# A change to a kernel

A Trainium2 kernel in Tile. Each change is traced through the code before it is run; then its result is given, and at the end why.

## The inputs

From the reference program:

~~~python
D_MODEL = 1024
BATCH = 1
SEQ = 1024
DEPTH = 1
DEC_BATCH = 1
DEC_SEQ = 4096
PAST_LEN = 128
HEAD_DIM = 64
N_HEADS = 8
KV_HEADS = 2
GROUP = N_HEADS // KV_HEADS
D_ATTN = N_HEADS * HEAD_DIM
D_KV = KV_HEADS * HEAD_DIM
D_CONV = D_MODEL // 2
CONV_GROUPS = 8
D_MIX = D_ATTN + D_CONV
WINDOW = 128
BLOCK = 128
KEY_SPAN = BLOCK + 2 * WINDOW
CONV_K = 31
CONV_PAD = (CONV_K - 1) // 2
PROJ_WIDTH = D_ATTN + 2 * D_KV + D_ATTN + 2 * D_CONV + D_CONV
SPLITS = (D_ATTN, D_ATTN + D_KV, D_ATTN + 2 * D_KV, 2 * D_ATTN + 2 * D_KV,
          2 * D_ATTN + 2 * D_KV + 2 * D_CONV)
EPS = 1e-6
NEG = -1e30
kernel_name = "hymba_swa_conformer_encoder"
_drawn_inputs = setup_inputs
def setup_inputs(seed: int = 0) -> dict:
    key = jax.random.key(seed)
    ks = jax.random.split(key, 12)
    f32 = jnp.float32
    x_prompt = jax.random.normal(ks[0], (BATCH, SEQ, D_MODEL), f32)
    x_sample = jax.random.normal(ks[1], (DEC_BATCH, DEC_SEQ, D_MODEL), f32)
    norm_g = 1.0 + 0.02 * jax.random.normal(ks[2], (DEPTH, D_MODEL), f32)
    w_in = jax.random.normal(ks[3], (DEPTH, D_MODEL, PROJ_WIDTH), f32) * D_MODEL ** -0.5
    attn_sink = 0.5 * jax.random.normal(ks[4], (DEPTH, N_HEADS), f32)
    dw_w = jax.random.normal(ks[5], (DEPTH, CONV_K, D_CONV), f32) * CONV_K ** -0.5
    dw_b = 0.02 * jax.random.normal(ks[6], (DEPTH, D_CONV), f32)
    conv_ln_g = 1.0 + 0.02 * jax.random.normal(ks[7], (DEPTH, D_CONV), f32)
    conv_ln_b = 0.02 * jax.random.normal(ks[8], (DEPTH, D_CONV), f32)
    w_out = jax.random.normal(ks[9], (DEPTH, D_MIX, D_MODEL), f32) * D_MIX ** -0.5
    final_g = 1.0 + 0.02 * jax.random.normal(ks[10], (D_MODEL,), f32)
    return {"x_prompt": x_prompt, "x_sample": x_sample, "norm_g": norm_g, "w_in": w_in,
            "attn_sink": attn_sink, "dw_w": dw_w, "dw_b": dw_b, "conv_ln_g": conv_ln_g,
            "conv_ln_b": conv_ln_b, "w_out": w_out, "final_g": final_g}
def setup_inputs(seed=0):
    import zlib
    import numpy as np
    out = dict(_drawn_inputs(seed))
    spreads = {}
    factors = {'norm_g': 6.787,
     'attn_sink': 8.0,
     'dw_b': 18.662,
     'conv_ln_g': 34.932,
     'conv_ln_b': 35.617,
     'final_g': 8.497}
    for name, (base, spread) in spreads.items():
        noise = np.random.default_rng([zlib.crc32(name.encode()), seed]).standard_normal(out[name].shape)
        drawn = base * np.exp(spread * noise) if base else spread * noise
        out[name] = __import__('jax').numpy.asarray(drawn.astype(out[name].dtype))
    for name, factor in factors.items():
        out[name] = (out[name] * factor).astype(out[name].dtype)
    return out
~~~

## The kernel

This version passes the check below. Parts that the changes do not touch are left out, as marked.

~~~python
import math
from contextlib import ExitStack
import concourse.bass as bass
import concourse.tile as tile
from concourse import mybir
from concourse._compat import with_exitstack
from concourse.masks import make_identity
F16 = mybir.dt.float16
F32 = mybir.dt.float32
F32R = mybir.dt.float32r
I32 = mybir.dt.int32
AF = mybir.ActivationFunctionType
ALU = mybir.AluOpType
AX = mybir.AxisListType
P = 128
D = 1024
KD = D // P
H = 8
DH = 64
G = 512
# ... lines 21 to 26 stand in the diff
EPS = 1e-6
XSCALE = 2.0 ** 8
VSCALE = 2.0 ** -17
GAMMA = 2.0 ** 35
PSCALE = 2.0 ** 14
MSCALE = 2.0 ** -45
LNMAX = 23.0
NT_A = 10
# ... lines 35 to 37 left out
class Buf:
    def __init__(self, tag, make, t=None):
        self.tag, self.make, self.t = tag, make, t
        self.state, self.left, self.last, self.live = {}, 0, 0.0, make is None
class Op:
    __slots__ = ("eng", "cost", "fn", "prio", "seq", "ndep", "succ", "ready", "start", "end", "alloc", "bufs", "add")
class Plan:
    LAT = {"PE": 0.0, "ACT": 90.0, "DVE": 70.0, "POOL": 60.0, "SP": 0.0}
    CROSS = 200.0
    DRAIN = 200.0
    NEAR = 30.0
    def __init__(self, tc):
        self.tc, self.ops, self.seq, self.shift = tc, [], 0, 0.0
        self.free = {e: 0.0 for e in self.LAT}
        self.dma = 0.0
        self.slots, self.queue = {}, {}
    def buf(self, pool, shape, dtype, tag, bufs):
# ... lines 55 to 57 left out
        if tag not in self.slots:
            self.slots[tag], self.queue[tag] = [0.0] * bufs, []
# ... lines 60 to 66 left out
    def op(self, eng, cost, fn, r=(), w=(), add=False):
        o = Op()
        o.add = add
        self.seq += 1
        o.eng, o.cost, o.fn, o.seq, o.prio = eng, cost, fn, self.seq, self.seq + self.shift
        o.succ, o.ready, o.end, o.start, o.alloc, o.bufs = [], 0.0, None, None, [], []
        deps = set()
        for items, write in ((r, False), (w, True)):
            for it in items:
                b, key = it if isinstance(it, tuple) else (it, None)
                if b.make and not b.state:
                    self.queue[b.tag].append(b)
                for k, (wr, rd) in b.state.items():
                    if key is None or k is None or k == key:
                        if wr is not None:
                            deps.add(wr)
                        if write:
                            deps.update(rd)
                if write:
                    if key is None:
                        b.state = {None: (o, [])}
                    else:
                        b.state[key] = (o, [])
                else:
                    b.state.setdefault(key, (None, []))[1].append(o)
                if b not in o.bufs:
                    o.bufs.append(b)
                    b.left += 1
        deps.discard(o)
        o.ndep = 0
        for d in deps:
            if d.end is None:
                d.succ.append(o)
                o.ndep += 1
            else:
                o.ready = max(o.ready, self._arrive(d, o))
        self.ops.append(o)
        return o
    def _arrive(self, d, o):
        if d.eng == o.eng:
            return d.end + self.LAT[d.eng]
        return d.end + self.CROSS + (self.DRAIN if d.eng == "PE" else 0.0)
    def _avail(self, o):
        t, taken = o.ready, {}
        for b in o.bufs:
            if b.live:
                continue
            s, n = self.slots[b.tag], taken.get(b.tag, 0)
            if len(s) <= n or self.queue[b.tag][n] is not b:
# ... lines 116 to 119 left out
    def flush(self):
        cand = {e: [o for o in self.ops if o.eng == e and o.ndep == 0] for e in self.free}
        left, order = len(self.ops), []
        while left:
            best = None
            for e, c in cand.items():
                f = self.free[e]
                for o in c:
# ... lines 128 to 131 left out
                    if best is None or k[0] < best[0][0] or (k[0] == best[0][0] and e == best[2].eng and k[1] < best[0][1]):
                        best = (k, s, o)
            if best is None:
                raise RuntimeError(f"the plan has no instruction that can start: {[(e, o.seq, [b.tag for b in o.alloc]) for e, c in cand.items() for o in c][:20]}")
            _, s, o = best
            cand[o.eng].remove(o)
            left -= 1
            o.start = s
            if o.add:
                self.free["POOL"] = s + 1200.0
                self.dma = max(self.dma, s + 1500.0) + o.cost
                o.end = self.dma + 3000.0
            elif o.eng == "SP":
                self.free["SP"] = s + 60.0
                self.dma = max(self.dma, s + 1200.0) + o.cost
                o.end = self.dma + 1700.0
            else:
                self.free[o.eng] = o.end = s + o.cost
            for b in o.bufs:
                if not b.live:
                    b.live = True
                    o.alloc.append(b)
                    self.slots[b.tag].remove(min(self.slots[b.tag]))
                    self.queue[b.tag].pop(0)
            for b in o.bufs:
# ... lines 157 to 163 stand in the diff
                if n.ndep == 0:
                    cand[n.eng].append(n)
            order.append(o)
        with self.tc.manual_schedule():
# ... lines 168 to 179 left out
def hymba_kernel(ctx, tc, x_p, x_s, w_in, norm_g, sink, dw_w, vecs, w_out, final_g, dist, y_p, y_s):
    nc = tc.nc
    V, S, T, GP = nc.vector, nc.scalar, nc.tensor, nc.gpsimd
    PSUM = bass.MemoryType.PSUM
    pl = Plan(tc)
    seqs = [(x_p, y_p, x_p.shape[0]), (x_s, y_s, x_s.shape[0])]
    groups = []
    for si, (_, _, L) in enumerate(seqs):
        for g in range(L // G):
            groups.append((si, g, L // G))
    NG = len(groups)
    def pool(stack, name, side="left", space=None):
        kw = {} if space is None else {"space": space}
        return stack.enter_context(tc.tile_pool(name=name, bufs=1, side=side, reuse_waits="tile", **kw))
# ... lines 194 to 200 left out
    def dma(dst, src, nbytes, r, w):
        pl.op("SP", nbytes / 326.0, lambda: nc.sync.dma_start(dst(), src()), r=r, w=w)
    def dma_add(dst, src, nbytes, r, w):
        pl.op("POOL", nbytes / 180.0, lambda: nc.gpsimd.dma_start(dst(), src(), accum_op=ALU.add), r=r, w=w, add=True)
# ... lines 205 to 210 left out
    ng = perm([P, KD], F32, "ng")
# ... lines 212 to 217 left out
    rsc_b = perm([P, KD], F32, "rsc")
    wmx_b = perm([P, KD], F32, "wmx")
# ... lines 220 to 226 left out
    pat = pool(st_a, "pat", side="right")
    psA = pool(st_a, "psA", side="right", space=PSUM)
    def small(pl_pool, n, tag, bufs=4, dt=F32, p=P):
        return pl.buf(pl_pool, [p, n], dt, tag, bufs)
    def rsqrt(sp, dst, v, pre, eng="POOL"):
        en, cost = (GP, 340 if pre == "x" else 900) if eng == "POOL" else (V, 80)
        yi = small(sp, 1, "rs_" + pre + "i", 2, I32)
        pl.op(eng, cost, lambda: en.tensor_scalar(yi.t, v.t.bitcast(I32), -0.5, 1597463007.0, ALU.mult, ALU.add), [v], [yi])
        cur, view = yi, (lambda b: b.t.bitcast(F32))
        for it in range(3):
            a, b = small(sp, 1, "rs_" + pre + "a", 2), small(sp, 1, "rs_" + pre + "b", 2)
            y = dst if it == 2 else small(sp, 1, "rs_" + pre + "y", 2)
            def step(cur=cur, view=view, a=a, b=b, y=y):
                pl.op(eng, cost + 80, lambda: en.tensor_scalar(a.t, view(cur), view(cur), v.t, ALU.mult, ALU.mult), [cur, v], [a])
                pl.op(eng, cost - 20, lambda: en.tensor_scalar(b.t, a.t, -0.5, 1.5, ALU.mult, ALU.add), [a], [b])
                pl.op(eng, cost, lambda: en.tensor_scalar(y.t, view(cur), b.t, None, ALU.mult), [cur, b], [y])
            step()
            cur, view = y, (lambda b: b.t)
    def rsqrt_neg(sp, dst, v, eng):
        en, cost = (GP, 1100) if eng == "POOL" else (V, 105)
        yi = small(sp, 1, "rn_i", 2, I32)
        pl.op(eng, cost, lambda: en.tensor_scalar(yi.t, v.t.bitcast(I32), -0.5, 1597463007.0, ALU.mult, ALU.add), [v], [yi])
        cur, view = yi, (lambda b: b.t.bitcast(F32))
        for it, c in enumerate((-3.0, -12.0, -768.0)):
            a = small(sp, 1, "rn_a", 2)
            y = dst if it == 2 else small(sp, 1, "rn_y", 2)
            def step(cur=cur, view=view, a=a, y=y, c=c):
                pl.op(eng, cost, lambda: en.tensor_scalar(a.t, view(cur), view(cur), v.t, ALU.mult, ALU.mult), [cur, v], [a])
                pl.op(eng, cost, lambda: en.tensor_scalar(y.t, a.t, c, view(cur), ALU.add, ALU.mult), [cur, a], [y])
            step()
            cur, view = y, (lambda b: b.t)
    def load_w(c, early):
        if early:
            tag = ("pe", "sg", "pe", "sg", "pe", "qst", "pe", "qst", "pe", "qst")[c]
            w = pl.buf(pat, [P, KD, P], F32, tag, {"pe": 3, "sg": 2, "qst": 2}[tag])
        else:
            w = pl.buf(pxA, [P, KD, P], F32, "xb", 2)
        dma(lambda: w.t, lambda: w_in[c], 524288, [x16[0]] if 8 <= c < NT_A else [], [w])
        if c in (3, 5, 6, 7):
            def by_k():
                for k in range(KD):
                    S.activation(w.t[:, k], w.t[:, k], AF.Copy, scale=ng.t[:, k : k + 1])
            pl.op("ACT", 2340, by_k, [ng, w], [w])
            return w
# ... lines 271 to 277 stand in the diff
            pl.op("DVE", 1140, lambda w=w, i=i: V.tensor_reduce(mx.t[:, i : i + 1], w.t, AX.XY, ALU.max, apply_absolute_value=True), [w], [(mx, i)])
        if n > 1:
            mr = small(smx, 1, "w_mr", 1)
# ... lines 281 to 286 stand in the diff
        m1, e2 = small(smx, 1, "w_m1", 2, p=1), small(smx, 2, "w_e2", 2, p=1)
        def power():
            V.tensor_reduce(m1.t, pt.t[0:1, 0, :], AX.X, ALU.max)
            V.tensor_scalar(m1.t, m1.t, 1e-12 if c in (T_K, T_Q) else 1e-30, None, ALU.max)
            V.tensor_scalar(e2.t[:, 0:1].bitcast(I32), m1.t.bitcast(I32), 0x7F800000, None, ALU.bitwise_and)
            V.tensor_scalar(e2.t[:, 1:2].bitcast(I32), e2.t[:, 0:1].bitcast(I32), 0x7F800000, None, ALU.bitwise_xor)
        pl.op("DVE", 760, power, [pt], [m1, e2])
        pb = pl.buf(psA, [P, 4, P], F32, ptag, pn)
        pl.op("PE", 230, lambda: T.matmul(pb.t[:, 0, 0:2], ones, e2.t, start=True, stop=True), [e2], [pb])
        sg = small(smx, 1, "w_sg", 2)
        def scales():
            V.tensor_scalar(sg.t, pb.t[:, 0, 1:2], 2.0 ** 12, None, ALU.mult)
            V.tensor_scalar(ucol[:, c : c + 1], pb.t[:, 0, 0:1], 2.0 ** -13 / XSCALE, None, ALU.mult)
            if c >= T_G:
                V.tensor_scalar(ucolh[:, c : c + 1], pb.t[:, 0, 0:1], 2.0 ** -14 / XSCALE, None, ALU.mult)
        pl.op("DVE", 280, scales, [pb], [sg, (ucol_b, c), (ucolh_b, c)])
        return sg
    def split_early(c, w, sg):
        w16 = pl.buf(wtsA, [P, 2, KD, P], F16, f"wA{c}", 1)
# ... lines 306 to 314 stand in the diff
        pl.op("POOL", 2200, lambda: GP.tensor_tensor(w16.t[:, 1], w.t, w16.t[:, 0], ALU.subtract), [w, w16], [w16])
        wd = dbuf([P, 2 * KD * P], F16, f"wd{c}")
        dma(lambda: wd.t, lambda: w16.t.rearrange("p a k c -> p (a k c)"), 524288, [w16], [wd])
        return wd
    def row_scales():
        ga, ba, pw = small(smx, 4, "rs_ga", 1), small(smx, 4, "rs_ba", 1), small(smx, 4, "rs_pw", 1)
        c = NT_A + 8
        rsc, gsc = rsc_b.t, gsc_b.t
        pl.op("DVE", 105, lambda: V.scalar_tensor_tensor(ga.t, vec_sb[:, 1], -1.0, vec_sb[:, 1], ALU.mult, ALU.max), [vec_b], [ga])
        pl.op("DVE", 105, lambda: V.scalar_tensor_tensor(ba.t, vec_sb[:, 2], -1.0, vec_sb[:, 2], ALU.mult, ALU.max), [vec_b], [ba])
        pl.op("DVE", 105, lambda: V.scalar_tensor_tensor(ga.t, ga.t, LNMAX, ba.t, ALU.mult, ALU.add), [ga, ba], [ga])
        pl.op("DVE", 105, lambda: V.tensor_tensor(ga.t, ga.t, ucol[:, c : c + 4], ALU.mult), [ga] + [(ucol_b, c + i) for i in range(4)], [ga])
        pl.op("DVE", 105, lambda: V.tensor_scalar(ga.t, ga.t, 2.0 ** 31, 1e-30, ALU.mult, ALU.max), [ga], [ga])
        pl.op("DVE", 105, lambda: V.tensor_scalar(pw.t.bitcast(I32), ga.t.bitcast(I32), 0x7F800000, None, ALU.bitwise_and), [ga], [pw])
        pl.op("DVE", 105, lambda: V.tensor_scalar(gsc.bitcast(I32), pw.t.bitcast(I32), 0x7F800000, None, ALU.bitwise_xor), [pw], [gsc_b])
        pl.op("DVE", 105, lambda: V.tensor_scalar(gsc, gsc, 2.0 ** 13, None, ALU.mult), [gsc_b], [gsc_b])
        pl.op("DVE", 105, lambda: V.tensor_scalar(rsc[:, 4:8], pw.t, 2.0 ** -14, None, ALU.mult), [pw], [(rsc_b, 1)])
        pl.op("DVE", 105, lambda: V.tensor_scalar(rsc[:, 0:4], ucolh[:, T_G : T_G + 4], ucol[:, T_V : T_V + 1], 1.0 / (VSCALE * PSCALE * MSCALE), ALU.mult, ALU.mult), [(ucolh_b, T_G + i) for i in range(4)] + [(ucol_b, T_V)], [(rsc_b, 0)])
    def max_wout(k):
        w = pl.buf(pxA, [P, D], F32, "xb", 2)
        dma(lambda: w.t, lambda: w_out[:, k, :], 524288, [], [w])
        pl.op("DVE", 1130, lambda: V.tensor_reduce(wmx_b.t[:, k : k + 1], w.t, AX.X, ALU.max, apply_absolute_value=True), [w], [(wmx_b, k)])
    def scale_wout():
        mr = small(smx, 1, "w_mr", 1)
        pl.op("DVE", 105, lambda: V.tensor_tensor(wmx_b.t, wmx_b.t, rsc_b.t, ALU.mult), [wmx_b, rsc_b], [wmx_b])
        pl.op("DVE", 105, lambda: V.tensor_reduce(mr.t, wmx_b.t, AX.X, ALU.max), [wmx_b], [mr])
        pt, pb = (pl.buf(psA, [P, 4, P], F32, "s", 3) for _ in range(2))
        pl.op("PE", 110, lambda: T.transpose(pt.t[0:1, 0, :], mr.t[:, 0:1], ident), [mr], [pt])
        m1, e2 = small(smx, 1, "w_m1", 2, p=1), small(smx, 2, "w_e2", 2, p=1)
        pl.op("DVE", 210, lambda: V.tensor_reduce(m1.t, pt.t[0:1, 0, :], AX.X, ALU.max), [pt], [m1])
        pl.op("DVE", 105, lambda: V.tensor_scalar(m1.t, m1.t, 1e-30, None, ALU.max), [m1], [m1])
        pl.op("DVE", 105, lambda: V.tensor_scalar(e2.t[:, 0:1].bitcast(I32), m1.t.bitcast(I32), 0x7F800000, None, ALU.bitwise_and), [m1], [e2])
        pl.op("DVE", 105, lambda: V.tensor_scalar(e2.t[:, 1:2].bitcast(I32), e2.t[:, 0:1].bitcast(I32), 0x7F800000, None, ALU.bitwise_xor), [e2], [e2])
        pl.op("PE", 230, lambda: T.matmul(pb.t[:, 0, 0:2], ones, e2.t, start=True, stop=True), [e2], [pb])
        sg = small(smx, 1, "w_sg", 2)
        pl.op("DVE", 105, lambda: V.tensor_scalar(sg.t, pb.t[:, 0, 1:2], 2.0 ** 13, None, ALU.mult), [pb], [sg])
        pl.op("DVE", 105, lambda: V.tensor_scalar(inv_b.t, pb.t[:, 0, 0:1], 2.0 ** -14, None, ALU.mult), [pb], [inv_b])
        pl.op("DVE", 105, lambda: V.tensor_scalar(rsc_b.t, rsc_b.t, sg.t, None, ALU.mult), [rsc_b, sg], [rsc_b])
    def split_wout(k, after):
        w = pl.buf(pxA, [P, D], F32, "xb", 2)
        dma(lambda: w.t, lambda: w_out[:, k, :], 524288, [after], [w])
# ... lines 356 to 368 stand in the diff
    def new_x16(gi):
        return pl.buf(pxA, [P, 2, KD, G], F16, "x16", 2)
    def prep_x(gi, x16, b, after=()):
        si, g, _ = groups[gi]
# ... lines 373 to 375 left out
        dma(lambda: xb.t, lambda: src[row : row + P, :], 524288, list(after), [xb])
        xt = pl.buf(pxA, [P, 2, D], F16, "xt", 2)
        ms, v, rs = small(smx, 1, "ms", 2), small(smx, 1, "msv", 2), small(smx, 1, "xrs", 2)
        pl.op("ACT", c_act(1024) + 100, lambda: S.activation(xt.t[:, 1], xb.t, AF.Square, scale=1.0 / math.sqrt(D), accum_out=ms.t), [xb], [(xt, 1), ms])
        pl.op("POOL", 250, lambda: GP.tensor_scalar(v.t, ms.t, EPS, XSCALE ** -2, ALU.add, ALU.mult), [ms], [v])
        rsqrt(smx, rs, v, "x")
        split_x(x16, b, xb, xt, rs, lambda: rs.t)
        if b == NB - 1:
            store_x(gi, x16)
    def split_x(x16, b, xb, xt, rs, rv):
        pl.op("ACT", c_act(1024, 1), lambda: S.activation(xt.t[:, 0], xb.t, AF.Copy, scale=rv()), [xb, rs], [(xt, 0)])
        pl.op("DVE", c_dve(1024, 1), lambda: V.scalar_tensor_tensor(xt.t[:, 1], xb.t, rv(), xt.t[:, 0], ALU.mult, ALU.subtract), [xb, rs, (xt, 0)], [(xt, 1)])
        dma_t(lambda: x16.t[:, :, :, b * P : (b + 1) * P].rearrange("p a k t -> p (a k) t"), lambda: xt.t.rearrange("p a c -> p (a c)"), 524288, [xt], [(x16, b)])
    def store_x(gi, x16):
        xd = dbuf([P, 2 * KD * G], F16, f"xd{gi}")
        dma(lambda: xd.t, lambda: x16.t.rearrange("p a k t -> p (a k t)"), 2097152, [x16], [xd])
        xscr[gi] = xd
    def load_first(b):
        xb = pl.buf(pxA, [P, D], F32, "xb", 2) if b < 2 else pl.buf(pat, [P, D], F32, "kst", 2)
        dma(lambda: xb.t, lambda: seqs[0][0][b * P : (b + 1) * P, :], 524288, [], [xb])
        return xb
    def square_first(xbs):
        ms = [small(smx, 2, "ms4", 2) for _ in range(NB // 2)]
        for b, xb in enumerate(xbs):
            sq = pl.buf(pxA, [P, 2, D], F16, "xt", 2)
            m = ms[b // 2]
            pl.op("ACT", c_act(1024) + 190, lambda b=b, xb=xb, sq=sq, m=m: S.activation(sq.t[:, 1], xb.t, AF.Square, scale=1.0 / math.sqrt(D), accum_out=m.t[:, b % 2 : b % 2 + 1]), [xb], [sq, (m, b % 2)])
        return ms
    def prep_first(x16, xbs):
        for i, ms in enumerate(square_first(xbs)):
            v, a, rs = (small(smx, 2, t, 2) for t in ("v4", "a4", "rs4"))
            y = small(smx, 2, "y4", 2, I32)
            def chain(ms=ms, v=v, a=a, rs=rs, y=y):
                V.tensor_scalar(v.t, ms.t, EPS, XSCALE ** -2, ALU.add, ALU.mult)
                V.tensor_scalar(y.t, v.t.bitcast(I32), -0.5, 1597463007.0, ALU.mult, ALU.add)
                z = y.t.bitcast(F32)
                for it in range(3):
                    V.tensor_tensor(a.t, z, z, ALU.mult)
                    V.scalar_tensor_tensor(a.t, a.t, -0.5, v.t, ALU.mult, ALU.mult)
                    V.scalar_tensor_tensor(rs.t, a.t, 1.5, z, ALU.add, ALU.mult)
                    z = rs.t
            pl.op("DVE", 1900, chain, [ms], [v, a, rs, y])
            for b in (2 * i, 2 * i + 1):
                first_block(x16, b, xbs[b], rs, b % 2)
        store_x(0, x16)
    def first_block(x16, b, xb, rs, c):
        if b % 2 == 0:
            pl.op("DVE", c_dve2(1024, 1), lambda: V.tensor_scalar(xb.t, xb.t, rs.t[:, c : c + 1], None, ALU.mult), [xb, rs], [xb])
        else:
            pl.op("ACT", c_act(1024, 1), lambda: S.activation(xb.t, xb.t, AF.Copy, scale=rs.t[:, c : c + 1]), [xb, rs], [xb])
        for hf in range(2):
            def half(hf=hf):
                pt = pl.buf(psq, [P, G], F32, "mm", 4)
                pv = lambda: pt.t.rearrange("p (k t) -> p k t", k=4)
# ... lines 430 to 435 left out
                pl.op("DVE", c_dve(512), lambda: V.tensor_tensor(dst(1), pv(), dst(0), ALU.subtract), [pt, (x16, (b, hf, 0))], [(x16, (b, hf, 1))])
# ... lines 437 to 445 left out
    def group_proj(gi, x16, own, prev, t):
        si, g, _ = groups[gi]
        kst, vst, qst, sg = own["k"], own["v"], own["q"], own["sg"]
        ps = inproj(wA[t], x16)
# ... lines 450 to 460 left out
                    pl.op("DVE", 712, lambda: V.scalar_tensor_tensor(lo()[r], ps.t[r], VSCALE, hi()[r], ALU.mult, ALU.subtract), [ps, (kst, (kv, 0))], [(kst, (kv, 2))])
                    pl.op("DVE", 712, lambda: V.scalar_tensor_tensor(lo()[o], ps.t[r], VSCALE, hi()[r], ALU.mult, ALU.subtract), [ps, (kst, (kv, 0))], [(kst, (kv, 3))])
                one()
        elif t == T_V:
# ... lines 465 to 471 left out
            pv = lambda: pt.t.rearrange("p b (k d) -> p b k d", k=2)
            pl.op("ACT", c_act(512), lambda: S.activation(vst.t[:, :, 0], pv(), AF.Copy), [pt], [(vst, 0)])
            pl.op("DVE", c_dve(512), lambda: V.tensor_tensor(vst.t[:, :, 1], pv(), vst.t[:, :, 0], ALU.subtract), [pt, (vst, 0)], [(vst, 1)])
# ... lines 475 to 481 left out
                    pl.op("DVE", 715, lambda: V.scalar_tensor_tensor(qst.t[o, h, :], ps.t[r], qc, qst.t[r, h, :], ALU.mult, ALU.subtract), [ps, (qst, (h, 0))], [(qst, (h, 1))])
# ... lines 483 to 486 left out
            pl.op("DVE", c_dve(512), lambda: V.scalar_tensor_tensor(sg.t[:, j, :], sg.t[:, j, :], 1.0, ps.t, ALU.add, ALU.mult), [(sg, j), ps], [(sg, j)])
    def attention(gi, qb, cur, prev):
        si, g, n_g = groups[gi]
        ab = g * NB + qb
        last = n_g * NB - 1
# ... lines 492 to 499 left out
        for kv in range(2):
            def one(kv=kv):
# ... lines 502 to 506 left out
                for hh in range(4):
                    def score(hh=hh):
# ... lines 509 to 511 left out
                        def mm():
                            q = qst.t[:, h, qcols]
                            T.matmul(sv(), q, kst.t[:, 2 * kv, kc0 : kc0 + n], start=True, stop=False)
                            T.matmul(sv(), q, kst.t[:, 2 * kv + 1, kc0 : kc0 + n], start=False, stop=True)
                        pl.op("PE", n * 0.85, mm, [(qst, (h, 0)), (qst, (h, 1)), kst], [s])
                        pl.op("DVE", 198 + n / 0.96, lambda: V.tensor_tensor_reduce(
                            sc_(hh), sv(), dist_b.t[:, kv, d0 : d0 + n], gcol[:, hh : hh + 1],
                            sink_sb[:, h : h + 1], ALU.add, ALU.min, nm.t[:, hh : hh + 1],
                        ), [s, dist_b, sink_b, gcol_b], [(pe, hh + 2), (nm, hh)])
                    score()
                pl.op("DVE", 105, lambda: V.tensor_tensor(dl.t, nm.t, sink_sb[:, 4 * kv : 4 * kv + 4], ALU.subtract), [nm], [dl])
# ... lines 523 to 526 left out
                def norm():
                    V.tensor_tensor(den.t, den.t, es.t, ALU.add)
# ... lines 529 to 534 left out
                    pl.op("DVE", c_dve(n, 1), lambda hh=hh: V.scalar_tensor_tensor(p16(hh, 1), sc_(hh), rc.t[:, hh : hh + 1], p16(hh, 0), ALU.mult, ALU.subtract), [rc, (pe, hh + 2)], [(pe, hh)])
                nk = len(kbs)
                dma_t(lambda: pT.t[:, : 8 * nk, :], lambda: flat().bitcast(F16)[:, : 8 * n], 2048 * n, [(pe, hh) for hh in range(4)], [pT])
                pTs.append(pT)
# ... lines 539 to 541 left out
        for i, kb in enumerate(kbs):
            vb = qb + kb
            vst = (cur if vb >= 0 else prev)["v"]
            for m, (a, lo) in enumerate(((0, 0), (0, 1), (1, 0))):
                def pv(i=i, vb=vb, vst=vst, m=m, a=a, lo=lo):
                    def mm():
                        for kv, r in enumerate((lo_half, hi_half)):
                            mov = pTs[kv].t[:, : 8 * nk, :].rearrange("p (h a i) t -> p h a i t", a=2, h=4)[:, :, a, i, :]
                            T.matmul(o.t[r], vst.t[:, vb % NB, lo, kv, :], mov, start=(i == 0 and m == 0), stop=(i == nk - 1 and m == 2))
                    pl.op("PE", 216 + 95 * (i == 0 and m == 0) + 204 * (i == len(kbs) - 1 and m == 2), mm, pTs + [vst], [o])
                pv()
        t2, mx = pl.buf(pat, [P, 4, P], F32, "t2", 1), pl.buf(pat, [P, 2, 4, P], F16, "mx", 1)
        sg = owner["sg"]
        pl.op("DVE", c_dve(512), lambda: V.tensor_tensor(t2.t, o.t, sg.t[:, :, qcols], ALU.mult), [o, sg], [t2])
        pl.op("ACT", c_act(512), lambda: S.activation(mx.t[:, 0], t2.t, AF.Copy, scale=MSCALE), [t2], [(mx, 0)])
        pl.op("DVE", c_dve(512, 1), lambda: V.scalar_tensor_tensor(mx.t[:, 1], t2.t, MSCALE, mx.t[:, 0], ALU.mult, ALU.subtract), [t2, (mx, 0)], [(mx, 1)])
        md = dbuf([P, 1024], F16, f"md{si}_{ab}")
        dma(lambda: md.t, lambda: mx.t.rearrange("p a j t -> p (a j t)"), 262144, [mx], [md])
        mscr[si, ab] = md
    smA = pool(st_a, "smA", side="right")
    wA, wd = {}, {}
    x16 = {0: new_x16(0)}
    own = {0: new_group(0)}
    dma(lambda: ng.t, lambda: norm_g, 4096, [], [ng])
    xbs = [load_first(0)]
    w_k = load_w(T_K, True)
    xbs += [load_first(b) for b in range(1, NB)]
# ... lines 569 to 575 stand in the diff
    first_weights([T_V])
    dma(lambda: sink_sb, lambda: sink, 4096, [], [sink_b])
    pl.op("DVE", 105, lambda: V.tensor_scalar(sink_sb, sink_sb, -1.0, None, ALU.mult), [sink_b], [sink_b])
    dma(lambda: dist_b.t[:, 0], lambda: dist, 196608, [], [dist_b])
    dma(lambda: vec_sb, lambda: vecs, 6144, [], [vec_b])
    dma(lambda: taps, lambda: dw_w, 63488, [], [taps_b])
# ... lines 582 to 585 left out
    ig = [small(smx, 1, f"ig{kv}", 1) for kv in range(2)]
    for hh in range(4):
        pl.op("DVE", 105, lambda hh=hh: V.tensor_scalar(gcol[:, hh : hh + 1], uq, uk, -GAMMA * 2.0 ** -(hh + 1), ALU.mult, ALU.mult), [(ucol_b, T_Q), (ucol_b, T_K)], [(gcol_b, hh)])
    pl.op("DVE", 125, lambda: V.reciprocal(ig[0].t, gcol[:, 3:4]), [(gcol_b, 3)], [ig[0]])
    for kv in (1, 0):
        pl.op("DVE", 105, lambda kv=kv: V.tensor_scalar(ig[kv].t, ig[0].t, -(2.0 ** -(4 + 4 * kv)), None, ALU.mult), [ig[0]], [ig[kv]])
        pl.op("DVE", c_dve(384, 1), lambda kv=kv: V.tensor_scalar(dist_b.t[:, kv], dist_b.t[:, 0], ig[kv].t, -1e38, ALU.mult, ALU.max), [dist_b, ig[kv]], [dist_b])
    x16[1] = new_x16(1)
    for i, t in enumerate((T_K, T_V, 6, 7, 2, 3, 4, 5, 8, 9)):
        group_proj(0, x16[0], own[0], None, t)
        if t in (6, 7):
            first_weights([t + 2])
        elif 4 <= i < 4 + NB:
            prep_x(1, x16[1], i - 4, [x16[0]])
    def slot(gi, blocks, i, qb):
        nb = len(blocks)
        attention(gi, qb, own[gi], own.get(gi - 1))
        if gi + 2 < NG:
            for b in range(NB if i == 0 else 0):
                prep_x(gi + 2, x16[gi + 2], b)
        if gi + 1 < NG:
            for t in range(i * NT_A // nb, (i + 1) * NT_A // nb):
                group_proj(gi + 1, x16[gi + 1], own[gi + 1], own[gi], t)
# ... lines 609 to 611 left out
    for gi in range(NG - 1):
        if gi + 1 < NG:
            own[gi + 1] = new_group(gi + 1)
        if gi + 2 < NG:
# ... lines 616 to 631 stand in the diff
        def load(c=c):
            t = pl.buf(wtsA, [P, 2, KD, P], F16, f"wA{c}", 1) if c < NT_A else pl.buf(pxA, [P, 2, KD, P], F16, "xt", 2)
            dma(lambda: t.t.rearrange("p a k c -> p (a k c)"), lambda: wd[c].t, 524288, [wd[c]], [t])
            wB.append(t)
        load()
    def start_b(gi, prev):
# ... lines 638 to 644 stand in the diff
        else:
            ph = prev["h"]
            pl.op("ACT", c_act(572), lambda: S.activation(h.t[:, :, 0:HALO], ph.t[:, :, G : G + HALO], AF.Copy), [ph], [(h, "a")])
        if g == n_g - 1:
            pl.op("POOL", 100, lambda: GP.memset(h.t[:, :, HALO + G :], 0.0), [], [(h, "b")])
# ... lines 650 to 663 stand in the diff
        pl.op("ACT", c_act(512, 1), lambda: S.activation(sgc.t[:, i, j, :], sgc.t[:, i, j, :], AF.Copy, scale=gsc_b.t[:, j : j + 1]), [(sgc, (i, j)), gsc_b], [(sgc, (i, j))])
    for j in range(4):
        def tap(j=j, c=NT_A + 2 * j):
            pl.op("DVE", 100, lambda: V.tensor_scalar(taps[:, j, :], taps[:, j, :], ucolh[:, c : c + 1], None, ALU.mult), [taps_b, (ucolh_b, c)], [(taps_b, j)])
        tap()
    for qb in blocks_of(NG - 1):
        attention(NG - 1, qb, own[NG - 1], own[NG - 2])
    B = {}
    curs = {0: start_b(0, None)}
    sgc = pl.buf(pxA, [P, 2, 4, G], F32, "x16", 2)
# ... lines 674 to 677 left out
    pl.hold(sgc, *wB, curs[0]["h"])
    pl.flush()
    pl.drop(*wB, curs[0]["h"])
    st_a.close()
    pb, smB = pool(ctx, "pb", side="right"), pool(ctx, "smB", side="right")
    B["pb"] = pb
    psB = pool(ctx, "psB", side="right", space=PSUM)
    fg = Buf(None, None, pb.tile([P, D], F32, name="fg"))
    wo = Buf(None, None, pb.tile([P, KD, 2, D], F16, name="wo"))
    def load_out(after):
        for k in range(KD):
            split_wout(k, after)
        dma(lambda: fg.t, lambda: final_g, 524288, [after], [fg])
        pl.op("ACT", c_act(1024), lambda: S.activation(fg.t, fg.t, AF.Copy, scale=-(2.0 ** -13)), [fg], [fg])
    def gates(cur):
        cur["gates"] = True
        for j in range(4):
            conv_gate(cur, j)
    def spare(i, shape, dtype):
        return pl.buf(wtsA, shape, dtype, f"wA{i}", 1)
    def conv_chunk(b0, nb, cur, extra=None):
        n = nb * P
        o0 = (b0 + 1) * P
        h = cur["h"]
        if extra is None:
            acc = [pl.buf(pb, [P, G], F32, f"acc{j}", 2 if j < 2 else 1) for j in range(4)]
        else:
# ... lines 705 to 710 stand in the diff
                    def prod(j=j, i=i, pp=pp):
                        k = TAPS - 1 - i
                        w = taps[:, j, k : k + 1]
                        src = lambda: h.t[:, j, o0 + k : o0 + k + n]
# ... lines 715 to 724 left out
            for k in range(TAPS - side):
                for j in pair:
                    def tap(j=j, k=k, pa=pa):
# ... lines 728 to 731 left out
                        if k == 0 and pa:
                            pl.op("DVE", c_dve(n, 1), lambda: V.scalar_tensor_tensor(a.t[:, :n], src(), w, pa.t[:, j % 2, :n], ALU.mult, ALU.add), hr + [(taps_b, j), pa], [a])
                        elif k == 0:
                            pl.op("DVE", c_dve2(n, 2), lambda: V.tensor_scalar(a.t[:, :n], src(), w, vec_sb[:, 0, j : j + 1], ALU.mult, ALU.add), hr + [(taps_b, j), vec_b], [a])
                        else:
                            pl.op("DVE", c_dve(n, 1), lambda: V.scalar_tensor_tensor(a.t[:, :n], src(), w, a.t[:, :n], ALU.mult, ALU.add), hr + [a], [a])
                    tap()
        return acc
    def ln_batch(acc, nb):
        cs, mv = [], small(smB, 2 * NB, "mv", 2)
        for i in range(nb):
# ... lines 743 to 746 left out
            pl.op("PE", 440, tr, acc, [c])
            st = small(smB, 6, "bst", 2)
            pl.op("DVE", c_dve(512), lambda c=c, st=st: V.bn_stats(st.t, c.t.rearrange("p j t -> p (j t)")), [c], [st])
            pl.op("DVE", 85, lambda i=i, st=st: V.bn_aggr(mv.t[:, 2 * i : 2 * i + 2], st.t), [st], [(mv, i)])
            cs.append(c)
        mean = lambda: mv.t.rearrange("p (i s) -> p i s", s=2)[:, :nb, 0]
        var = lambda: mv.t.rearrange("p (i s) -> p i s", s=2)[:, :nb, 1]
        v, rs, nmr, a = (small(smB, NB, t, 2) for t in ("lv", "lrs", "nmr", "la"))
        y = small(smB, NB, "ly0", 2, I32)
        def chain():
            c = slice(0, nb)
            V.tensor_scalar(v.t[:, c], var(), EPS, None, ALU.add)
            V.tensor_scalar(y.t[:, c], v.t[:, c].bitcast(I32), -0.5, 1597463007.0, ALU.mult, ALU.add)
            z = y.t[:, c].bitcast(F32)
            for it in range(3):
                V.tensor_tensor(a.t[:, c], z, z, ALU.mult)
                V.scalar_tensor_tensor(a.t[:, c], a.t[:, c], -0.5, v.t[:, c], ALU.mult, ALU.mult)
                V.scalar_tensor_tensor(rs.t[:, c], a.t[:, c], 1.5, z, ALU.add, ALU.mult)
                z = rs.t[:, c]
            V.scalar_tensor_tensor(nmr.t[:, c], mean(), -1.0, z, ALU.mult, ALU.mult)
        pl.op("DVE", 1900, chain, [mv], [v, y, a, rs, nmr])
        return cs, rs, nmr
    def ln_norm(st, i):
        cs, rs, nmr = st
        xn = pl.buf(pb, [P, 4, P], F32, "xn", 2)
        pl.op("ACT", 790, lambda: S.activation(xn.t, cs[i].t, AF.Identity, bias=nmr.t[:, i : i + 1], scale=rs.t[:, i : i + 1]), [cs[i], nmr, rs], [xn])
        return xn
    def ln_act(qb, xn, cur, prev):
        own_g = (cur if qb >= 0 else prev)["gi"] % 2
# ... lines 776 to 779 left out
        pl.op("PE", 440, tr, [xn], [bk])
        z = pl.buf(pb, [P, 4, P], F32, "xn", 2)
        mc = pl.buf(pb, [P, 2, 4, P], F16, "mc", 4)
        for j in range(4):
            def act(j=j):
                pl.op("ACT", c_act(128, 2), lambda: S.activation(z.t[:, j, :], bk.t[:, j, :], AF.Silu, bias=vec_sb[:, 2, j : j + 1], scale=vec_sb[:, 1, j : j + 1]), [bk, vec_b], [(z, j)])
            act()
        pl.op("DVE", c_dve(512), lambda: V.tensor_tensor(z.t, z.t, sgc.t[:, own_g, :, (qb % NB) * P : (qb % NB + 1) * P], ALU.mult), [z] + [(sgc, (own_g, j)) for j in range(4)], [z])
# ... lines 788 to 803 stand in the diff
        ma = pl.buf(pb, [P, 2, 4, P], F16, "ma", 2)
        md = mscr[si, ab]
        dma(lambda: ma.t.rearrange("p a j t -> p (a j t)"), lambda: md.t, 262144, [md], [ma])
        po = [pl.buf(psq, [P, 512], F32, "mm", 4) for _ in range(2)]
        out_mm(po, ma, 0)
        return po
    def out_second(gi, qb, po, mc, eng="POOL"):
        en = GP if eng == "POOL" else V
# ... lines 812 to 818 stand in the diff
        if late:
            dma(lambda: yb.t, lambda: src[ab * P : (ab + 1) * P, :], 524288, [], [yb])
        for hf in range(2):
            def half(hf=hf):
                xs = lambda: yb.t[:, hf * 512 : (hf + 1) * 512]
                if late:
                    pl.op("DVE", c_dve(512, 1), lambda: V.scalar_tensor_tensor(xs(), po[hf].t, inv_b.t, xs(), ALU.mult, ALU.add), [po[hf], (yb, hf), inv_b], [(yb, hf)])
                else:
                    pl.op("ACT", c_act(512), lambda: S.activation(xs(), po[hf].t, AF.Copy, scale=inv_b.t), [po[hf], inv_b], [(yb, hf)])
            half()
        if not late:
            dma_add(lambda: yb.t, lambda: src[ab * P : (ab + 1) * P, :], 524288, [yb], [yb])
        for hf in range(2):
            def square(hf=hf):
                sq = pl.buf(pb, [P, 512], mybir.dt.bfloat16, "sq", 2)
# ... lines 834 to 841 stand in the diff
                    pl.op("DVE", c_dve(512, 1), lambda: V.scalar_tensor_tensor(yb.t[:, c], yb.t[:, c], rs.t, fg.t[:, c], ALU.mult, ALU.mult), [(yb, hf), rs, fg], [(yb, hf)])
                    dma(lambda: dst[ab * P : (ab + 1) * P, c], lambda: yb.t[:, c], 262144, [(yb, hf)], [])
                last()
            return
        pl.op("DVE", c_dve(1024, 1), lambda: V.scalar_tensor_tensor(yb.t, yb.t, rs.t, fg.t, ALU.mult, ALU.mult), [yb, rs, fg], [yb])
        dma(lambda: dst[ab * P : (ab + 1) * P, :], lambda: yb.t, 524288, [yb], [])
# ... lines 848 to 852 left out
    for gi in range(NG):
        si, g, n_g = groups[gi]
        cur, prev = curs[gi], curs.get(gi - 1)
# ... lines 856 to 861 left out
        for b0, nb in chunks:
            acc = conv_chunk(b0, nb, cur, (6, 7) if gi == NG - 1 and nb == NB else None)
            fast = lambda qb, m: "DVE" if gi == NG - 1 and qb >= NB - m else "POOL"
            st = ln_batch(acc, nb)
            mc = {0: ln_act(b0, ln_norm(st, 0), cur, prev)}
            if gi + 1 < NG and "gates" not in curs[gi + 1]:
                gates(curs[gi + 1])
            for i in range(nb):
                po = out_first(gi, b0 + i)
                if i + 1 < nb:
                    mc[i + 1] = ln_act(b0 + i + 1, ln_norm(st, i + 1), cur, prev)
                out_second(gi, b0 + i, po, mc[i], fast(b0 + i, 2))
                if gi + 2 < NG and nb > 1:
# ... lines 875 to 881 stand in the diff
    pl.flush()
_ORDER = ["x_p", "x_s", "w_in", "norm_g", "sink", "dw_w", "vecs", "w_out", "final_g", "dist"]
def kernel(**inputs):
    import numpy as np
# ... lines 886 to 892 left out
    pair = lambda m: [m[:, (j + 4 * s) * DH : (j + 4 * s + 1) * DH] for j in range(4) for s in range(2)]
    q, k, v = w[:, 0:512], w[:, 512:640], w[:, 640:768]
    ga, val, gate, gc = w[:, 768:1280], w[:, 1280:1792], w[:, 1792:2304], w[:, 2304:2816]
    cols = [k, v] + pair(q) + pair(ga)
    for j in range(4):
        cols += [val[:, j * P : (j + 1) * P], gate[:, j * P : (j + 1) * P]]
    cols.append(gc)
    w = np.concatenate(cols, axis=1)
    wo = a["w_out"][0]
    rows = [wo[(j + 4 * s) * DH : (j + 4 * s + 1) * DH] for j in range(4) for s in range(2)] + [wo[512:]]
    wo = np.concatenate(rows, axis=0)
# ... lines 904 to 907 left out
    arrays = {
        "x_p": x_p.reshape(bp * lp, D),
        "x_s": x_s.reshape(bs * ls, D),
        "w_in": w.reshape(KD, P, 22, P).transpose(2, 1, 0, 3),
        "norm_g": col(a["norm_g"][0], KD),
# ... lines 913 to 915 left out
        "w_out": wo.reshape(KD, P, D).transpose(1, 0, 2),
# ... lines 917 to 921 left out
    args = [nc.dram_tensor(n, arrays[n].shape, F32, kind="ExternalInput").ap() for n in _ORDER]
    args.append(nc.dram_tensor("y_p", (lp, D), F32, kind="ExternalOutput").ap())
    args.append(nc.dram_tensor("y_s", (ls, D), F32, kind="ExternalOutput").ap())
# ... lines 925 to 929 left out
~~~

## The check

Each version is built for the chip and then run in the instruction-level simulator with its race detector on. The run must end, and the outputs must be finite and agree with the reference within bounds. A version can fail by a data race, a semaphore race, a deadlock, NaN or inf, wrong values, a read of memory that it has not written, or a refusal by the build. The simulator fills memory that was never written with NaN and refuses most reads of bytes that still belong to an earlier tile. Tile gives a tile its slot at its first write; tiles of one tag take their slots in the order in which the code first writes them, while other ready work may be reordered; a deadlock over slots is found when the kernel is built.

## Change 1, to the kernel above

~~~diff
--- before.py
+++ after.py
@@ -21,6 +21,7 @@
 NB = G // P
 TAPS = 31
 SIDE = 4
+LASTSIDE = 0, 6
 PAD = 15
 HALO = P + PAD
 HW = HALO + G + PAD
@@ -157,7 +158,7 @@
                 b.left -= 1
                 b.last = max(b.last, o.end)
                 if b.left == 0 and b.tag in self.slots:
-                    self.slots[b.tag].append(b.last + self.CROSS)
+                    self.slots[b.tag].append(b.last + self.CROSS + (400.0 if b.tag == "s" else 0.0))
             for n in o.succ:
                 n.ndep -= 1
                 n.ready = max(n.ready, self._arrive(o, n))
@@ -271,7 +272,7 @@
         en, cost = (V, 1200) if c < T_G else (GP, 2100)
         pl.op("DVE" if c < T_G else "POOL", cost, lambda: en.tensor_tensor(w.t, w.t, ng.t[:, :, None].to_broadcast([P, KD, P]), ALU.mult), [ng, w], [w])
         return w
-    def scale_w(c, ws, early):
+    def absmax_w(c, ws):
         n = len(ws)
         mx = small(smx, 4, "w_mx", 2)
         for i, w in enumerate(ws):
@@ -281,6 +282,8 @@
             pl.op("DVE", 105, lambda: V.tensor_reduce(mr.t, mx.t[:, :n], AX.X, ALU.max), [mx], [mr])
         else:
             mr = mx
+        return mr
+    def scale_w(c, mr):
         ptag, pn = "s", 3
         pt = pl.buf(psA, [P, 4, P], F32, ptag, pn)
         pl.op("PE", 110, lambda: T.transpose(pt.t[0:1, 0, :], mr.t[:, 0:1], ident), [mr], [pt])
@@ -306,9 +309,11 @@
         pl.op("ACT", c_act(1024, 1), lambda: S.activation(w16.t[:, 0], w.t, AF.Copy, scale=sg.t), [w, sg], [w16])
         pl.op("DVE", c_dve(1024, 1), lambda: V.scalar_tensor_tensor(w16.t[:, 1], w.t, sg.t, w16.t[:, 0], ALU.mult, ALU.subtract), [w, sg, w16], [w16])
         return w16
-    def split_late(c):
+    def load_late(c):
         w = load_w(c, False)
-        sg = scale_w(c, [w], False)
+        return w, absmax_w(c, [w])
+    def split_late(c, w, mr):
+        sg = scale_w(c, mr)
         w16 = pl.buf(pxA, [P, 2, KD, P], F16, "xt", 2)
         pl.op("ACT", c_act(1024, 1), lambda: S.activation(w.t, w.t, AF.Copy, scale=sg.t), [w, sg], [w])
         pl.op("ACT", c_act(1024), lambda: S.activation(w16.t[:, 0], w.t, AF.Copy), [w], [w16])
@@ -356,13 +361,13 @@
         sc = lambda: rsc_b.t[:, k : k + 1]
         pl.op("ACT", c_act(1024, 1), lambda: S.activation(wo.t[:, k, 0], w.t, AF.Copy, scale=sc()), [w, rsc_b], [(wo, k)])
         pl.op("DVE", c_dve(1024, 1), lambda: V.scalar_tensor_tensor(wo.t[:, k, 1], w.t, sc(), wo.t[:, k, 0], ALU.mult, ALU.subtract), [w, rsc_b, (wo, k)], [(wo, k)])
-    def inproj(w16, x16):
+    def inproj(w16, x16, pieces=False):
         ps = pl.buf(psq, [P, G], F32, "mm", 4)
         for k in range(KD):
             def mm(k=k):
                 for i, (a, b) in enumerate(((0, 0), (0, 1), (1, 0))):
                     T.matmul(ps.t, w16.t[:, a, k, :], x16.t[:, b, k, :], start=(k == 0 and i == 0), stop=(k == KD - 1 and i == 2))
-            pl.op("PE", 648, mm, [w16, x16], [ps])
+            pl.op("PE", 648, mm, [w16] + ([(x16, ("k", k // 2, a)) for a in range(2)] if pieces else [x16]), [ps])
         return ps
     xscr, mscr = {}, {}
     dist_b = Buf(None, None, pat.tile([P, 2, 3 * P], F32, name="dist_sb"))
@@ -569,7 +574,7 @@
     prep_first(x16[0], xbs)
     def first_weights(cs, ws=None):
         ws = ws or [load_w(c, True) for c in cs]
-        sg = scale_w(cs[0], ws, True)
+        sg = scale_w(cs[0], absmax_w(cs[0], ws))
         for c, w in zip(cs, ws):
             wA[c] = split_early(c, w, sg)
     first_weights([T_K], [w_k])
@@ -616,16 +621,19 @@
             x16[gi + 2] = new_x16(gi + 2)
         blocks = blocks_of(gi)
         for i, qb in enumerate(blocks):
+            if gi < 6 and i == 1:
+                first = load_late(NT_A + 2 * gi)
             slot(gi, blocks, i, qb)
-            if gi < 6 and i in (1, 2):
-                c = 2 * gi + i - 1
-                wd[c] = split_late(NT_A + c)
-        if gi >= 6:
-            if gi == 6:
+            if gi < 6 and i == 1:
+                wd[2 * gi] = split_late(NT_A + 2 * gi, *first)
+                second = load_late(NT_A + 2 * gi + 1)
+            if gi < 6 and i == 2:
+                wd[2 * gi + 1] = split_late(NT_A + 2 * gi + 1, *second)
+            if gi in (6, 7) and i in (1, 2):
+                for k in range(2):
+                    max_wout(4 * (gi - 6) + 2 * (i - 1) + k)
+            if gi == 7 and i == 3:
                 row_scales()
-            for k in range(4 * (gi - 6), min(KD, 4 * (gi - 6) + 4)):
-                max_wout(k)
-            if gi == 7:
                 scale_wout()
     wB = []
     for c in range(NT_B):
@@ -638,7 +646,12 @@
         si, g, n_g = groups[gi]
         x16 = new_x16(gi)
         xd = xscr[gi]
-        dma(lambda: x16.t.rearrange("p a k t -> p (a k t)"), lambda: xd.t, 2097152, [xd], [x16])
+        xv = lambda: xd.t.rearrange("p (a k t) -> p a k t", a=2, k=KD)
+        for i in range(4):
+            def piece(ks=slice(2 * i, 2 * i + 2), i=i):
+                for a in range(2):
+                    dma(lambda: x16.t[:, a, ks], lambda: xv()[:, a, ks], 262144, [xd], [(x16, ("k", i, a))])
+            piece()
         h = pl.buf(pxA, [P, 4, HW], F32, "h", 1) if gi % 2 == 0 else pl.buf(B["pb"], [P, 4, HW], F32, "h1", 1)
         if g == 0:
             pl.op("POOL", 300, lambda: GP.memset(h.t[:, :, 0:HALO], 0.0), [], [(h, "a")])
@@ -650,14 +663,14 @@
         return {"h": h, "x": x16, "gi": gi}
     def glu(cur, j):
         h = cur["h"]
-        pv = inproj(wB[2 * j], cur["x"])
-        pg = inproj(wB[2 * j + 1], cur["x"])
+        pv = inproj(wB[2 * j], cur["x"], True)
+        pg = inproj(wB[2 * j + 1], cur["x"], True)
         th = lambda: h.t[:, j, HALO : HALO + G]
         cg = NT_A + 2 * j + 1
         pl.op("ACT", c_act(512, 1), lambda: S.activation(th(), pg.t, AF.Tanh, scale=ucolh[:, cg : cg + 1]), [pg, (ucolh_b, cg)], [(h, j)])
         pl.op("DVE", c_dve(512), lambda: V.scalar_tensor_tensor(th(), th(), 1.0, pv.t, ALU.add, ALU.mult), [pv, (h, j)], [(h, j)])
     def conv_gate(cur, j):
-        ps = inproj(wB[8 + j], cur["x"])
+        ps = inproj(wB[8 + j], cur["x"], True)
         i = cur["gi"] % 2
         c = NT_A + 8 + j
         pl.op("ACT", c_act(512, 1), lambda: S.activation(sgc.t[:, i, j, :], ps.t, AF.Silu, scale=ucol[:, c : c + 1]), [ps, (ucol_b, c)], [(sgc, (i, j))])
@@ -705,6 +718,8 @@
             acc = [pl.buf(pb, [P, G], F32, f"acc{j}", 2) for j in range(2)] + [spare(i, [P, G], F32) for i in extra]
         for pair in ((0, 1), (2, 3)):
             pa, side = None, SIDE if n > P and cur["gi"] else 0
+            if n > P and cur["gi"] == NG - 1:
+                side = LASTSIDE[pair[0] // 2]
             for i in range(side):
                 pp = pl.buf(pb, [P, 2, G], F32, "pp" if i else "pa", 2)
                 for j in pair:
@@ -788,16 +803,16 @@
         pl.op("ACT", c_act(512), lambda: S.activation(mc.t[:, 0], z.t, AF.Copy), [z], [(mc, 0)])
         pl.op("DVE", c_dve(512), lambda: V.tensor_tensor(mc.t[:, 1], z.t, mc.t[:, 0], ALU.subtract), [z, (mc, 0)], [(mc, 1)])
         return mc
-    def out_mm(po, m, k0):
-        for k in range(k0, k0 + 4):
+    def out_mm(po, m, k0, halves=((0, 1),)):
+        for hs, k in [(hs, k) for hs in halves for k in range(k0, k0 + 4)]:
             for a, b in ((0, 0), (0, 1), (1, 0)):
-                def mm(k=k, a=a, b=b):
-                    for hf in range(2):
+                def mm(k=k, a=a, b=b, hs=hs):
+                    for hf in hs:
                         T.matmul(
                             po[hf].t, m.t[:, a, k - k0, :], wo.t[:, k, b, hf * 512 : (hf + 1) * 512],
                             start=(k == 0 and a == 0 and b == 0), stop=(k == KD - 1 and a == 1),
                         )
-                pl.op("PE", 432, mm, [(m, a) if k0 else m, (wo, k)], po)
+                pl.op("PE", 216 * len(hs), mm, [(m, a) if k0 else m, (wo, k)], [po[hf] for hf in hs])
     def out_first(gi, qb):
         si, g, n_g = groups[gi]
         ab = g * NB + qb
@@ -812,7 +827,7 @@
         si, g, n_g = groups[gi]
         ab = g * NB + qb
         src, dst = seqs[si][0], seqs[si][1]
-        out_mm(po, mc, 4)
+        out_mm(po, mc, 4, ((0,), (1,)) if eng == "DVE" else ((0, 1),))
         yb = pl.buf(pb, [P, D], F32, "yb", 3)
         ms, v, rs = small(smB, 2, "ms2", 2), small(smB, 1, "v2", 2), small(smB, 1, "r2", 2)
         late = en is V
@@ -834,8 +849,20 @@
                 xs = lambda: yb.t[:, hf * 512 : (hf + 1) * 512]
                 pl.op("ACT", c_act(512) + 100, lambda: S.activation(sq.t, xs(), AF.Square, scale=1.0 / math.sqrt(D), accum_out=ms.t[:, hf : hf + 1]), [(yb, hf)], [sq, (ms, hf)])
             square()
-        pl.op(eng, 900 if en is GP else 140, lambda: en.tensor_scalar(v.t, ms.t[:, 0:1], ms.t[:, 1:2], EPS, ALU.add, ALU.add), [ms], [v])
-        rsqrt_neg(smB, rs, v, eng)
+        if late:
+            y, a = small(smB, 1, "y2", 2, I32), small(smB, 1, "a2", 2)
+            def chain():
+                V.tensor_scalar(v.t, ms.t[:, 0:1], ms.t[:, 1:2], EPS, ALU.add, ALU.add)
+                V.tensor_scalar(y.t, v.t.bitcast(I32), -0.5, 1597463007.0, ALU.mult, ALU.add)
+                z = y.t.bitcast(F32)
+                for c in (-3.0, -12.0, -768.0):
+                    V.tensor_scalar(a.t, z, z, v.t, ALU.mult, ALU.mult)
+                    V.tensor_scalar(rs.t, a.t, c, z, ALU.add, ALU.mult)
+                    z = rs.t
+            pl.op("DVE", 1900, chain, [ms], [v, y, a, rs])
+        else:
+            pl.op(eng, 900, lambda: en.tensor_scalar(v.t, ms.t[:, 0:1], ms.t[:, 1:2], EPS, ALU.add, ALU.add), [ms], [v])
+            rsqrt_neg(smB, rs, v, eng)
         if late:
             for hf in range(2):
                 def last(c=slice(hf * 512, (hf + 1) * 512), hf=hf):
@@ -875,7 +902,7 @@
                     if i == 0:
                         curs[gi + 2] = start_b(gi + 2, curs[gi + 1])
                     else:
-                        for j in range(4)[-4 + 2 * (i - 1) :][: 2 if i < nb - 1 else 4]:
+                        for j in range(4) if gi + 3 == NG else range(4)[-4 + 2 * (i - 1) :][: 2 if i < nb - 1 else 4]:
                             if j not in curs[gi + 2].setdefault("glu", []):
                                 curs[gi + 2]["glu"].append(j)
                                 glu(curs[gi + 2], j)
~~~

### Trace

1. The diff in order.
- `LASTSIDE = 0, 6` is a new tuple of product-tap counts for the last group.
- `flush` adds 400 to the modelled free time of tag "s".
- `scale_w` is split into `absmax_w` (returns `mr`) and `scale_w(c, mr)`. `split_late` gains `load_late`.
- `inproj` gains `pieces`, which reads x16 through keys `("k", k // 2, a)`.
- `first_weights` is adapted to the split.
- The main loop moves the late weight loads and `max_wout`.
- `start_b` replaces one x16 DMA by eight keyed ones (tag "x16").
- `glu` and `conv_gate` pass `True`.
- `conv_chunk` chooses `side` from `LASTSIDE`.
- `out_mm` gains `halves`, touching `po[0]` and `po[1]` ("mm" PSUM banks).
- `out_second` gets a fused DVE `chain` (`y2`, `a2`).
- The glu schedule issues all four j when `gi + 3 == NG`.

2. Flush constant. It changes only a modelled time in `self.slots`, so emission order may move but each dependency stays. It closes.

3. `absmax_w`/`scale_w`. `mr` is `mx` when n is 1, and `mx` column 0 is written by the reduce keyed `(mx, i)`. The transpose reads `mr.t[:, 0:1]` with `[mr]`, a whole-buffer read that collects every key. `w_mx` has 2 slots: `first`'s mx is consumed by `split_late` before `second`'s is created, so at most one late mx is open. It closes.

4. Could the moved `load_late` starve tag "xb" (2 slots)? For gi=0, i=1: `first` takes one slot before `slot(...)`. `prep_x` runs only at `i == 0` (`range(NB if i == 0 else 0)`), so in that slot no prep block queues behind it. After `slot`, `split_late` needs an "s" bank, queued behind attention's "s" uses, which do not depend on `first`. Then `second` is loaded and is split after slot 2, before the next group's `prep_x`. No cycle appears in the printed lines.

5. `max_wout` indices. gi=6, i=1: k=0,1; i=2: k=2,3. gi=7, i=1: k=4,5; i=2: k=6,7. All eight columns of `wmx_b` are written. `row_scales` and `scale_wout` run at gi=7, i=3. `blocks_of` is left out; `own.get(gi - 1)` and the negative block numbers handled elsewhere fit four blocks for a middle group, but the printed lines do not settle it.

6. The piecewise x16 load. The new lines are:
`def piece(ks=slice(2 * i, 2 * i + 2), i=i):`
`for a in range(2):`
`dma(lambda: x16.t[:, a, ks], lambda: xv()[:, a, ks], 262144, [xd], [(x16, ("k", i, a))])`.
Do `ks`, `i` and `a` have the right values when the lambdas run? `ks` and `i` are default arguments, fixed for each piece. `a` is a local variable of `piece`, captured by closure, not bound as a default.

7. When are the lambdas called? `dma` wraps them: `lambda: nc.sync.dma_start(dst(), src())`, passed as `fn` to `pl.op`. `op` stores `fn` in `o.fn` and appends the Op; it never calls it. Buffers made by `pl.buf` have no tile until `flush` puts them in `o.alloc`, and `flush` collects `order` before entering `with self.tc.manual_schedule():`. The emission lines are left out, but no printed line of `op` evaluates `fn`, so the call comes at `flush`, after `piece` has returned.

8. By hand, piece i=0: the loop makes Op A with key ("k",0,0) and Op B with key ("k",0,1). The keys are evaluated at once and differ. The loop then ends with the shared cell `a` equal to 1. At flush, Op A copies `xv()[:, 1, 0:2]` to `x16.t[:, 1, 0:2]`, and Op B does exactly the same. Piece i=1 writes `x16.t[:, 1, 2:4]` twice; the last piece, i=3, writes `x16.t[:, 1, 6:8]` twice. Across the eight DMAs `x16.t[:, 0, :]`, that is 8 × 512 fp16 = 8192 bytes per partition, is never written.

9. Does another line write that half? `prep_x`/`split_x` and `first_block` write stage-A x16 tiles. `start_b` makes a fresh one with `x16 = new_x16(gi)` and the eight DMAs are its only writers; the old single DMA that covered both halves is removed. Nearby code binds its loop variables (`def mm(k=k)`, `lambda hh=hh`), so nothing in the framework rebinds them.

10. Who reads the half? `inproj` with `(a, b)` in `((0, 0), (0, 1), (1, 0))` streams `x16.t[:, b, k, :]`; the first matmul of every k uses b=0. `glu(cur, 0)` for the first start_b group, k=0, i=0, therefore reads `x16.t[:, 0, 0, :]`. The plan thinks key ("k",0,0) was written by Op A, so it lets the matmul go. The tile got its slot at the first DMA; the other half still holds bytes of an earlier tag "x16" tile or unwritten bytes.

11. Could the duplicate write fail earlier as a race? Both DMAs write identical bytes of the same tile with SP as issuer. The Trainium skill says DMAs on one queue are not ordered in completion, but Tile tracks write-after-write and places a semaphore wait, so no unordered pair follows. The two also hold the same data.

12. Remaining places, briefly.
- `out_mm` with `((0,), (1,))`: each half is its own PSUM buffer, with `start` at k=0 in `out_first` and `stop` at k=7, a=1. Four matmuls of a half then the other; groups lie in different "mm" banks. It closes.
- `LASTSIDE`: pair (0,1) has side 0, so `pa` stays None and k=0 uses the bias form with 31 taps; pair (2,3) has 6 products and 25 taps, 31 in total. It closes on the printed lines.
- `chain` in `out_second`: `v`, `y`, `a`, `rs` are written before read, all on DVE under Tile's waits; its `z` is used at once, not deferred. It closes.
- glu with `range(4)` at i=1: the "glu" list prevents repeats.

13. Weighing. The unwritten half of x16 is certain on every schedule and is met at the first glu matmul of stage B, well before any output row. The simulator refuses most reads of bytes that still belong to an earlier tile or were never written, so the read itself should be flagged before NaN or wrong sums can reach an output. The forecast is a read of memory not written by this tile.

Verdict before the run: it reads memory that it has not written, or goes out of bounds (chance of passing: 3 in 100).

### Result

The version read memory that it had not written, or went out of bounds.

~~~text
RuntimeError: Attempt to read data for sbuf tensor x16_4499_7799 (id: 1218) accessed memory that's potentially conflicting with
  - x16_2931_6168 (line 58, id: 977)
~~~

## Trying a fix

Step 8 found this fault. The message's reader, x16_4499_7799, is a stage-B tile whose half 0 no DMA wrote; those bytes still belong to x16_2931_6168, an earlier tile with the same name prefix. The repair must bind `a` when each lambda is made.

~~~diff
--- before.py
+++ after.py
@@ -651,5 +651,5 @@
             def piece(ks=slice(2 * i, 2 * i + 2), i=i):
                 for a in range(2):
-                    dma(lambda: x16.t[:, a, ks], lambda: xv()[:, a, ks], 262144, [xd], [(x16, ("k", i, a))])
+                    dma(lambda a=a: x16.t[:, a, ks], lambda a=a: xv()[:, a, ks], 262144, [xd], [(x16, ("k", i, a))])
             piece()
         h = pl.buf(pxA, [P, 4, HW], F32, "h", 1) if gi % 2 == 0 else pl.buf(B["pb"], [P, 4, HW], F32, "h1", 1)
~~~

With `a=a` in both lambdas the eight DMAs cover both halves and all four pairs of k, so every key names the bytes that its DMA writes and `inproj` reads only written bytes. `dma` calls `dst()` and `src()` without arguments, so the defaults hold. What remains is a second fault that the first one hid: slot order in the moved late loads, the `LASTSIDE` products or the split output halves. None shows in the printed lines. Chance of passing: 86 in 100.

The patched version passed the check.

The pass confirms that binding `a` lets the eight keyed copies stand with the rest of the change; the patched version was not run on a chip. It cures the fault, adds no order and gives up nothing of the change. "The repair must bind `a` when each lambda is made" is too strong: one DMA over both halves in `start_b` would also write all bytes, at the cost of the split load.

## Why change 1 failed

The deciding rule is Python's: a closure reads a loop variable when it is called, not when it is made. It is in the code, joined to the checker's refusal of bytes that belong to an earlier tile. Before the change one DMA without a loop variable wrote both halves. A chip would be harmed: the copies put nothing in half 0, so the matmuls would multiply leftover bytes.

The trace in hindsight. The forecast was right. Step 8 decided it, on step 6's sight of the unbound `a`; step 7's emission time rested on left-out flush lines and is borne out by the message. Step 10's "an earlier tag "x16" tile or unwritten bytes" is settled as the earlier tile.

Step 12 is false where it says "Four matmuls of a half then the other". It is 4 values of k times 3 products, so 12 matmuls per half in that call; the conclusion about separate `po` buffers stands.

Step 5 rested on the left-out `blocks_of`, and step 11's Tile wait was not shown by the printed lines. The patched version keeps the moved weight loads, `LASTSIDE`, `halves`, `chain` and the keyed pieces, so their closings hold in the simulator. Step 11's duplicate writes are absent from it, and the failing run's message names only the refused read, so that point stays open.

To carry over. When a loop makes callables that are stored and run after the loop has moved on, check that each loop variable used in those lambdas is bound per trip, especially where dependency keys are evaluated at once and so look right.
